# A change to a kernel

A Trainium2 kernel in Tile for eight cores. Each change is traced through the code before it is run; then its result is given, and at the end why.

## The inputs

From the reference program:

~~~python
D_MODEL = 1024
BATCH = 1
SEQ = 512
DEPTH = 1
CHUNK = 64
D_RNN = 1024
RNN_BLOCKS = 16
RNN_BLOCK_DIM = D_RNN // RNN_BLOCKS
CONV_WIDTH = 4
LRU_C = 8.0
N_HEADS = 16
N_KV_HEADS = 4
HEAD_DIM = 64
D_ATTN = N_HEADS * HEAD_DIM
D_KV = N_KV_HEADS * HEAD_DIM
IDX_HEADS = 8
IDX_DIM = 64
TOPK_MAX = 256
D_FF = 4 * D_MODEL
N_BRANCHES = 2
EPS = 1e-6
SPLITS = (D_RNN, D_RNN, D_ATTN, D_KV, D_KV, IDX_HEADS * IDX_DIM, IDX_DIM, IDX_HEADS, N_BRANCHES * D_MODEL)
D_IN = D_RNN + D_RNN + D_ATTN + D_KV + D_KV + IDX_HEADS * IDX_DIM + IDX_DIM + IDX_HEADS + N_BRANCHES * D_MODEL
kernel_name = "hybrid_rglru_dsa_block"
_drawn_inputs = setup_float32
def setup_float32(seed: int = 0) -> dict:
    key = jax.random.key(0)
    ks = jax.random.split(key, 24)
    f32 = jnp.float32
    def nrm(k, shape, scale):
        return jax.random.normal(k, shape, f32) * scale
    a0 = jax.random.uniform(ks[9], (DEPTH, D_RNN), f32, 0.9, 0.999) ** (1.0 / LRU_C)
    rg_lambda = jnp.log(a0) - jnp.log1p(-a0)
    return {
        "x": nrm(ks[0], (BATCH, SEQ, D_MODEL), 1.0),
        "norm1_w": 1.0 + nrm(ks[1], (DEPTH, D_MODEL), 0.02),
        "w_in": nrm(ks[2], (DEPTH, D_MODEL, D_IN), D_MODEL ** -0.5),
        "conv_w": nrm(ks[3], (DEPTH, CONV_WIDTH, D_RNN), CONV_WIDTH ** -0.5),
        "conv_b": nrm(ks[4], (DEPTH, D_RNN), 0.02),
        "rg_wa": nrm(ks[5], (DEPTH, RNN_BLOCKS, RNN_BLOCK_DIM, RNN_BLOCK_DIM), RNN_BLOCK_DIM ** -0.5),
        "rg_ba": nrm(ks[6], (DEPTH, D_RNN), 0.02),
        "rg_wx": nrm(ks[7], (DEPTH, RNN_BLOCKS, RNN_BLOCK_DIM, RNN_BLOCK_DIM), RNN_BLOCK_DIM ** -0.5),
        "rg_bx": nrm(ks[8], (DEPTH, D_RNN), 0.02),
        "rg_lambda": rg_lambda,
        "q_norm_w": 1.0 + nrm(ks[10], (DEPTH, HEAD_DIM), 0.02),
        "k_norm_w": 1.0 + nrm(ks[11], (DEPTH, HEAD_DIM), 0.02),
        "idx_k_norm_w": 1.0 + nrm(ks[12], (DEPTH, IDX_DIM), 0.02),
        "w_o_rnn": nrm(ks[13], (DEPTH, D_RNN, D_MODEL), D_RNN ** -0.5),
        "w_o_attn": nrm(ks[14], (DEPTH, D_ATTN, D_MODEL), D_ATTN ** -0.5),
        "gate_b": nrm(ks[15], (DEPTH, N_BRANCHES, D_MODEL), 0.02),
        "w_out": nrm(ks[16], (DEPTH, D_MODEL, D_MODEL), D_MODEL ** -0.5),
        "norm2_w": 1.0 + nrm(ks[17], (DEPTH, D_MODEL), 0.02),
        "w_ff_in": nrm(ks[18], (DEPTH, D_MODEL, D_FF), D_MODEL ** -0.5),
        "w_ff_out": nrm(ks[19], (DEPTH, D_FF, D_MODEL), D_FF ** -0.5),
    }
def setup_float32(seed=0):
    import zlib
    import numpy as np
    out = dict(_drawn_inputs(seed))
    spreads = {}
    factors = {'norm1_w': 4.131,
     'rg_ba': 8.0,
     'rg_bx': 8.0,
     'q_norm_w': 8.0,
     'k_norm_w': 8.0,
     'idx_k_norm_w': 7.249,
     'gate_b': 8.0,
     'norm2_w': 9.116}
    for name, (base, spread) in spreads.items():
        noise = np.random.default_rng([zlib.crc32(name.encode()), seed]).standard_normal(out[name].shape)
        drawn = base * np.exp(spread * noise) if base else spread * noise
        out[name] = __import__('jax').numpy.asarray(drawn.astype(out[name].dtype))
    for name, factor in factors.items():
        out[name] = (out[name] * factor).astype(out[name].dtype)
    return out
def setup_inputs():
    return {k: jnp.asarray(v).astype(jnp.bfloat16) for k, v in setup_float32(0).items()}
~~~

## The kernel

This version passes the check below. Parts that the changes do not touch are left out, as marked.

~~~python
import ml_dtypes
import numpy as np
import concourse.bass as bass
from concourse import mybir
from concourse.kernels.custom_comms.mesh import (
    tile_mesh_allgather_device, tile_mesh_alltoall_device, tile_mesh_einops_device)
BF = mybir.dt.bfloat16
F32 = mybir.dt.float32
ACT = mybir.ActivationFunctionType
ALU = mybir.AluOpType
AX = mybir.AxisListType
CORES = ("core_a", "core_b", "hbm")
GROUPS = [list(range(8))]
EPS = 1e-6
def input_shard_spec():
    return {
        "x": (None, CORES, None),
        "conv_w": (None, None, CORES),
        "conv_b": (None, CORES),
        "rg_wa": (None, CORES, None, None),
        "rg_ba": (None, CORES),
        "rg_wx": (None, CORES, None, None),
# ... lines 23 to 27 left out
    }
def _constants():
    ident = np.eye(128, dtype=np.float32)
    misc = np.kron(np.eye(16), np.full((4, 4), 1.0 / 1024)).astype(np.float32)
    sel = np.zeros((128, 4, 64), np.float32)
    for rt in range(128):
        for f in range(4):
            sel[rt, f, (rt % 16) * 4 + f] = 1.0
    key = np.arange(512)
    vis = np.zeros((8, 512), np.float32)
    for c in range(8):
        vis[c] = np.where(key < 64 * (c + 1), -key * 1e-20, -1e30)
    return ident.astype(ml_dtypes.bfloat16), misc, vis, sel.reshape(128, 256).astype(ml_dtypes.bfloat16)
def kernel(tc, ins, outs):
# ... lines 42 to 45 left out
    d_misc = nc.inline_tensor(misc_np, name="c_misc")
    d_sel = nc.inline_tensor(sel_np, name="c_sel")
    d_vis = nc.inline_tensor(vis_np, name="c_vis")
    w_in = ins["w_in"][0]
    def gather(dst, src, pattern, stream):
        tile_mesh_allgather_device(tc, dst, src, pattern, replica_groups=GROUPS, stream=stream)
    with (
# ... lines 53 to 58 left out
    ):
        def P(shape, dt=F32, tag="a", bufs=None):
            return psp.tile(shape, dt, name="ps_" + tag, tag=tag, bufs=bufs or {"a": 5, "t": 2, "acc": 1}[tag])
        def ins_of(i):
            return i.ins if hasattr(i, "ins") else i
        def after(i, on, why):
            tc.add_manual_dep(ins_of(i), ins_of(on).name,
                              mybir.DependencyInfo(mybir.DependencyClass.Sync, mybir.DependencyReason.DATA), reason=why)
        def kp(src):
            return src.rearrange("(k p) c -> p k c", p=128)
        xo = act.tile([64, 1024], BF, name="xo", tag="xo")
        nc.sync.dma_start(out=xo[:], in_=ins["x"][0])
        vecA = cst.tile([16, 128], BF, name="vecA")
        nc.vector.memset(vecA[:], 0.0)
        nc.scalar.dma_start(out=vecA[0:8, :], in_=ins["norm1_w"][0].rearrange("(a b) -> a b", b=128))
        identb = cst.tile([128, 128], BF, name="identb")
# ... lines 75 to 77 left out
        w_ik = wts.tile([128, 8, 72], BF, name="w_ik")
        nc.sync.dma_start(out=w_ik[:], in_=kp(w_in[:, 4096:4168]))
        lamc = cst.tile([128, 1], BF, name="lamc")
        nc.scalar.dma_start(out=lamc[:], in_=ins["rg_lambda"][:].rearrange("o (p c) -> p (o c)", c=1))
        w_iq = [wts.tile([128, 8, 256], BF, name=f"w_iq{h}", tag=f"w_iq{h}") for h in range(2)]
        for hf in range(2):
            nc.sync.dma_start(out=w_iq[hf][:], in_=kp(w_in[:, 3584 + hf * 256:3840 + hf * 256]))
        w_kv = wts.tile([128, 8, 512], BF, name="w_kv", tag="s8a")
        nc.sync.dma_start(out=w_kv[:], in_=kp(w_in[:, 3072:3584]))
        vecB = cst.tile([32, 128], BF, name="vecB")
# ... lines 88 to 94 left out
        for r0, nm in ((18, "k_norm_w"), (19, "q_norm_w")):
# ... lines 96 to 99 left out
        vis = cst.tile([128, 256], F32, name="vis")
        for hf in range(2):
# ... lines 102 to 104 left out
        for nm in ("rg_wa", "rg_wx"):
            t = wts.tile([128, 128], BF, name="bd_" + nm)
# ... lines 107 to 110 left out
        ones = cst.tile([128, 1], F32, name="ones")
        nc.vector.memset(ones[:], 1.0)
        nhalf = cst.tile([128, 8], F32, name="nhalf")
        nc.vector.memset(nhalf[:], -0.5)
        zer = cst.tile([1, 640], BF, name="zer")
        nc.vector.memset(zer[:], 0.0)
        blk = cst.tile([128, 2], F32, name="blk")
# ... lines 118 to 120 left out
        lst = act.tile([128, 129], F32, name="lst")
        nc.vector.memset(lst[:, 0:1], 3.0e38)
        identf = cst.tile([128, 128], F32, name="identf")
        nc.vector.tensor_copy(identf[:], identb[:])
        foldm = cst.tile([128, 64], F32, name="foldm")
        nc.vector.tensor_tensor(foldm[:], identf[:, 0:64], identf[:, 64:128], ALU.add)
        wps = P([128, 512], tag="acc")
        def warm(n):
            for _ in range(n):
                nc.tensor.matmul(wps[:, 0:128], lhsT=identb[:], rhs=identb[:], start=True, stop=True)
        xps = P([128, 8, 64], BF, tag="t")
# ... lines 132 to 136 left out
        vt = cst.tile([128, 16], F32, name="vt")
        nc.vector.tensor_copy(vt[:], vps[:])
        nw1, iw_n = vt[:, 0:8], vt[:, 8:9]
        o32 = act.tile([128, 8, 64], F32, name="o32", tag="o32")
        oh = act.tile([128, 8, 64], BF, name="oh")
        ol = act.tile([128, 8, 64], BF, name="ol")
        nc.vector.tensor_tensor(o32[:], xps[:], nw1.unsqueeze(2).to_broadcast([128, 8, 64]), ALU.mult)
        nc.vector.tensor_copy(oh[:], o32[:])
        w_ikd = wts.tile([128, 8, 128], BF, name="w_ikd")
        for hf in range(2):
            nc.vector.tensor_copy(w_ikd[:, :, hf * 64:(hf + 1) * 64], w_ik[:, :, 0:64])
        nc.vector.tensor_tensor(ol[:], o32[:], oh[:], ALU.subtract)
        junk = wrk.tile([128, 1024], BF, name="junk", tag="raw")
        sso = act.tile([64, 1], F32, name="sso")
        nc.scalar.activation(junk[0:64, :], xo[:], ACT.Square, accum_out=sso[:])
        st2 = act.tile([64, 2], F32, name="st2")
        nc.vector.tensor_scalar(st2[:, 0:1], sso[:], 1.0 / 1024, EPS, ALU.mult, ALU.add)
        ep2 = act.tile([128, 1], F32, name="ep2")
# ... lines 155 to 160 left out
        sqk = act.tile([64, 64], F32, name="sqk")
        nc.scalar.activation(sqk[:], ikps[0:64, :], ACT.Square)
        ikw = act.tile([128, 64], F32, name="ikw")
        nc.vector.tensor_scalar(ikw[:], ikps[:], iw_n, None, ALU.mult)
        sps = P([64, 1])
        nc.tensor.matmul(sps[:], lhsT=sqk[:], rhs=blk[0:64, 0:1], start=True, stop=True)
        nc.vector.tensor_tensor(st2[:, 1:2], sps[:], ep2[0:64, :], ALU.add)
        rs2 = act.tile([64, 2], F32, name="rs2")
        nc.gpsimd.tensor_tensor(rs2[:], st2[:], nhalf[0:64, 0:2], ALU.pow)
        sp1 = act.tile([128, 4], F32, name="sp1")
        nc.scalar.activation(sp1[:, 0:1], lamc[:], ACT.Abs)
        nc.scalar.activation(sp1[:, 1:2], sp1[:, 0:1], ACT.Exp, scale=-1.0)
        nc.scalar.activation(sp1[:, 2:3], sp1[:, 1:2], ACT.Ln, bias=1.0)
        nc.scalar.activation(sp1[:, 1:2], sp1[:, 0:1], ACT.Exp, scale=-1.0)
        xoT = act.tile([128, 8, 64], BF, name="xoT")
        nc.scalar.copy(xoT[:], xps[:])
        iqps = [P([128, 2, 64], tag="t"), P([128, 2, 64])]
        def iq_cols(c):
            for n, (k, r) in enumerate([(k, r) for k in range(8) for r in (oh, ol)]):
                nc.tensor.matmul(iqps[c // 2][:, c % 2, :], lhsT=w_iq[c // 2][:, k, c % 2 * 128:c % 2 * 128 + 128],
                                 rhs=r[:, k, :], start=(n == 0), stop=(n == 15))
# ... lines 182 to 187 left out
        ik32 = act.tile([128, 64], F32, name="ik32")
        nc.vector.tensor_tensor(ik32[:], ikw[:], rob[1][:], ALU.mult)
        iko = act.tile([128, 2, 64], BF, name="iko")
        nc.vector.tensor_copy(iko[:, 0, :], ik32[:])
        e0last = nc.vector.tensor_tensor(iko[:, 1, :], ik32[:], iko[:, 0, :], ALU.subtract)
        ika = act.tile([128, 2, 512], BF, name="ika")
        gather(ika[:], iko[:], "R p a c -> S p a (R c)", "e0")
        robs = act.tile([128, 64], F32, name="robs")
        nc.scalar.copy(robs[:], rob[0][:])
        ho = act.tile([128, 8, 64], BF, name="ho")
        nc.vector.tensor_tensor(ho[:], o32[:], robs[:].unsqueeze(1).to_broadcast([128, 8, 64]), ALU.mult)
        hT = act.tile([128, 8, 512], BF, name="hT", tag="hT")
        gather(hT[:], ho[:], "R p k c -> S p k (R c)", "e0b")
        chain = []
        def wload(t, src, on=None):
            d = nc.sync.dma_start(out=t, in_=src)
            if len(chain) >= 3:
                after(d, chain[-3], "few loads in flight")
            if on is not None:
                after(d, on, "load order")
            chain.append(d)
        def wcol(name, off, n, on=None):
            t = wts.tile([128, 8, n], BF, name=name)
            wload(t[:], kp(w_in[:, bass.ds(pid * n + off, n)]), on)
            return t
        def wrows(name, src, kt, n, pieces, on=None, tag=None):
            t = wts.tile([128, kt, n], BF, name=name, tag=tag or name)
            z = kt // pieces
            for i in range(pieces):
                wload(t[:, i * z:(i + 1) * z, :], kp(src)[:, i * z:(i + 1) * z, :], on)
            return t
        w_rx = wcol("w_rx", 0, 128, e0last)
        w_q = [wrows(f"w_q{h}", w_in[:, 2048 + h * 512:2560 + h * 512], 8, 512, 2, e0last) for h in range(2)]
        w_rg = wcol("w_rg", 1024, 128)
        w_g = wcol("w_g", 4168, 256)
        w_oa = wrows("w_oa", ins["w_o_attn"][0], 8, 1024, 4)
        w_or = wrows("w_or", ins["w_o_rnn"][0], 8, 1024, 4)
        w_out = wrows("w_out", ins["w_out"][0], 8, 1024, 4)
        blk4 = cst.tile([64, 64], F32, name="blk4")
        wload(blk4[:], d_misc[:])
        sel = cst.tile([128, 4, 64], BF, name="sel")
        wload(sel[:].rearrange("p a b -> p (a b)"), d_sel[:])
        for c in range(1, 4):
            iq_cols(c)
        iqh = act.tile([128, 4, 64], BF, name="iqh")
        iql = act.tile([128, 4, 64], BF, name="iql")
        for h in range(2):
            hsl = slice(2 * h, 2 * h + 2)
            nc.scalar.copy(iqh[:, hsl, :], iqps[h][:])
            nc.vector.tensor_tensor(iql[:, hsl, :], iqps[h][:], iqh[:, hsl, :], ALU.subtract)
        accs = act.tile([128, 512], F32, name="accs", tag="accs")
        for j in range(4):
# ... lines 240 to 244 left out
            if j == 0:
                iwps = P([64, 8], tag="t")
                for n, (k, r) in enumerate([(k, r) for k in range(8) for r in (oh, ol)]):
                    nc.tensor.matmul(iwps[:], lhsT=r[:, k, :], rhs=w_ik[:, k, 64:72], start=(n == 0), stop=(n == 15))
                iw2 = act.tile([128, 4], F32, name="iw2")
                iwr = iwps[:].rearrange("p (j t) -> p j t", t=2)
                nc.vector.tensor_copy(iw2[0:64, :], iwr[:, :, 0])
                nc.vector.tensor_copy(iw2[64:128, :], iwr[:, :, 1])
                nc.vector.tensor_scalar(sp1[:, 3:4], lamc[:], -1.0, 0.0, ALU.mult, ALU.max)
                sp4 = act.tile([128, 2], F32, name="sp4")
                nc.vector.tensor_scalar(sp4[:, 0:1], sp1[:, 2:3], sp1[:, 3:4], 4.0, ALU.add, ALU.mult)
                nc.vector.tensor_scalar(sp4[:, 1:2], sp4[:, 0:1], -1.0, None, ALU.mult)
            if j == 1:
                vps2 = P([128, 32], BF, tag="t")
                nc.tensor.transpose(vps2[:], vecB[:], identb[0:32, 0:32])
                vtB = cst.tile([128, 32], F32, name="vtB")
                nc.scalar.copy(vtB[:], vps2[:])
                cw = vtB[:, 8:12]
                dg = cst.tile([128, 4, 128], BF, name="dg")
# ... lines 264 to 269 left out
            else:
                rl = wrk.tile([128, 512], F32, name="rl", tag="raw")
                nc.scalar.activation(rl[:], sp[:], ACT.Relu)
                nc.vector.scalar_tensor_tensor(accs[:], rl[:], iw2[:, j:j + 1], accs[:], ALU.mult, ALU.add)
        kvps = P([128, 2, 64], tag="t")
        for c in range(2):
            for n, (k, r) in enumerate([(k, r) for k in range(8) for r in (oh, ol)]):
                nc.tensor.matmul(kvps[:, c, :], lhsT=w_kv[:, k, c * 128:(c + 1) * 128], rhs=r[:, k, :],
                                 start=(n == 0), stop=(n == 15))
        cps = P([128, 256])
        for hf in range(2):
            nc.tensor.matmul(cps[hf * 64:(hf + 1) * 64, :], lhsT=foldm[:], rhs=accs[:, hf * 256:(hf + 1) * 256],
                             start=True, stop=True)
        sc = act.tile([128, 256], F32, name="sc")
        nc.vector.tensor_tensor(sc[:], cps[:], vis[:], ALU.add)
        wk = act.tile([128, 256], F32, name="wk")
        def rounds(lo, hi):
            for r in range(lo, hi):
                cur = sc if r == 0 else wk
                m8 = lst[:, 1 + 8 * r:9 + 8 * r]
                nc.vector.max(m8, cur[:])
                if r < 15:
                    nc.vector.match_replace(wk[:], m8, cur[:], -3.0e38)
        rounds(0, 11)
        nw2, cb, kw = vtB[:, 0:8], vtB[:, 12:13], vtB[:, 18:19]
        hb = cst.tile([128, 5], F32, name="hb")
        nc.gpsimd.tensor_scalar(hb[:], vtB[:, 13:18], 0.5, None, ALU.mult)
        qw = cst.tile([128, 1], F32, name="qw")
        nc.gpsimd.tensor_scalar(qw[:], vtB[:, 19:20], -0.125, None, ALU.mult)
        def sums(raw, nch, dup, nm):
            sq = act.tile([128, nch, 64], F32, name="sq" + nm, tag="n0" + nm)
            nc.scalar.activation(sq[:], raw[:], ACT.Square)
            n2 = 1 if dup else 2
            s_ps = P([128, nch // 2, n2], tag="t")
            for j in range(nch // 2):
                if dup:
                    nc.tensor.matmul(s_ps[:, j, :], lhsT=sq[0:64, 2 * j:2 * j + 2, :].rearrange("p a b -> p (a b)"),
                                     rhs=blk[0:64, 0:1], start=True, stop=True)
                else:
                    nc.tensor.matmul(s_ps[:, j, :], lhsT=sq[:, 2 * j:2 * j + 2, :].rearrange("p a b -> p (a b)"),
                                     rhs=blk[:], start=True, stop=True)
            f = act.tile([128, nch // 2 * n2], F32, name="f" + nm)
            nc.scalar.activation(f[:], s_ps[:].rearrange("p a b -> p (a b)"), ACT.Identity, bias=ep2[:, 0:1])
            fr = act.tile([128, nch // 2, n2], F32, name="fr" + nm)
            nc.gpsimd.tensor_tensor(fr[:].rearrange("p a b -> p (a b)"), f[:], nhalf[:, 0:nch // 2 * n2], ALU.pow)
            return fr
        def bcast(fr, nch, dup):
            b_ps = P([128, nch, 64])
            for j in range(nch // 2):
                dst = b_ps[:, 2 * j:2 * j + 2, :].rearrange("p a b -> p (a b)")
                if dup:
                    nc.tensor.matmul(dst, lhsT=fr[:, j, 0:1].to_broadcast([128, 128]), rhs=identf[:], start=True, stop=True)
                else:
                    for gl in range(2):
                        nc.tensor.matmul(dst[gl * 64:(gl + 1) * 64, :], lhsT=fr[:, j, gl:gl + 1].to_broadcast([128, 64]),
                                         rhs=identf[:], start=True, stop=True)
            return b_ps
        def qbcast(fr):
            return bcast(fr, 8, False)
        def apply(raw, fr, nch, dup, wvec, hi, lo, nm):
            b_ps = bcast(fr, nch, dup)
            bs = act.tile([128, nch, 64], F32, name="bs" + nm, tag="n0" + nm)
            nc.scalar.activation(bs[:], b_ps[:], ACT.Copy, scale=wvec)
            n32 = act.tile([128, nch, 64], F32, name="n32" + nm)
            nc.gpsimd.tensor_tensor(n32[:], raw[:], bs[:], ALU.mult)
            nc.scalar.copy(hi, n32[:])
            return nc.gpsimd.tensor_tensor(lo, n32[:], hi, ALU.subtract)
        def proj(w, c=0):
            ps = P([128, 512])
            for k in range(8):
                nc.tensor.matmul(ps[:], lhsT=w[:, k, c * 128:(c + 1) * 128], rhs=hT[:, k, :], start=(k == 0), stop=(k == 7))
            return ps
        kraw = act.tile([128, 2, 2, 64], F32, name="kraw")
        for d in range(2):
            for e in range(2):
                nc.scalar.copy(kraw[d * 64:(d + 1) * 64, :, e, :], kvps[e * 64:(e + 1) * 64, :, :])
        rps = proj(w_rx)
        kr4 = kraw[:].rearrange("p a b c -> p (a b) c")
        qraw = act.tile([128, 8, 64], F32, name="qraw", tag="qraw")
        def q_half(hf):
            qps = P([128, 4, 64])
            for j in range(4):
                for n, (k, r) in enumerate([(k, r) for k in range(8) for r in (oh, ol)]):
                    nc.tensor.matmul(qps[:, j, :], lhsT=w_q[hf][:, k, j * 128:(j + 1) * 128],
                                     rhs=r[:, k, :], start=(n == 0), stop=(n == 15))
            return qps
        rx = act.tile([128, 515], BF, name="rx")
        nc.gpsimd.memset(rx[:, 0:3], 0.0)
        nc.scalar.copy(rx[:, 3:515], rps[:])
        qp0 = q_half(0)
        nc.scalar.copy(qraw[:, 0:4, :], qp0[:])
        frk = sums(kr4, 4, True, "k")
        vvps = P([128, 2, 64], tag="t")
        for c in range(2):
            for k in range(8):
                nc.tensor.matmul(vvps[:, c, :], lhsT=w_kv[:, k, 256 + c * 128:384 + c * 128], rhs=ho[:, k, :],
                                 start=(k == 0), stop=(k == 7))
        xcp = P([128, 512])
        for j in range(4):
            nc.tensor.matmul(xcp[:], lhsT=dg[:, j, :], rhs=rx[:, j:j + 512], start=(j == 0), stop=(j == 3))
        xcb = act.tile([128, 512], BF, name="xcb")
        nc.scalar.activation(xcb[:], xcp[:], ACT.Identity, bias=cb)
        vo = act.tile([128, 2, 64], BF, name="vo")
        nc.scalar.copy(vo[:], vvps[:])
        vT = act.tile([128, 2, 512], BF, name="vT")
        gather(vT[:], vo[:], "R p a c -> S p a (R c)", "e1v")
        qp1 = q_half(1)
        kvs = act.tile([128, 2, 4, 64], BF, name="kvs")
        apply(kr4, frk, 4, True, kw, kvs[:, 0], kvs[:, 1], "k")
        kva = act.tile([128, 8, 512], BF, name="kva")
        gather(kva[:], kvs[:].rearrange("p a b c -> p (a b) c"), "R p a c -> S p a (R c)", "e1k")
        nc.scalar.copy(qraw[:, 4:8, :], qp1[:])
        frq = sums(qraw, 8, False, "q")
        ths = []
        for b in range(2):
            ps = P([128, 512])
            nc.tensor.matmul(ps[:], lhsT=bd[b][:], rhs=xcb[:], start=True, stop=True)
            th = act.tile([128, 512], F32, name=f"th{b}", tag=f"th{b}")
            nc.scalar.activation(th[:], ps[:], ACT.Tanh, bias=hb[:, b:b + 1], scale=0.5)
            ths.append(th)
        ga = act.tile([128, 512], F32, name="ga", tag="ga")
        nc.scalar.activation(ga[:], ths[0][:], ACT.Exp, scale=sp4[:, 1:2], bias=sp4[:, 1:2])
        gt = act.tile([128, 512], F32, name="gt", tag="gt")
        nc.scalar.activation(gt[:], ths[0][:], ACT.Tanh, scale=sp4[:, 0:1], bias=sp4[:, 0:1])
        g1 = act.tile([128, 512], F32, name="g1", tag="g1")
        nc.scalar.activation(g1[:], ga[:], ACT.Square)
        ix = act.tile([128, 512], F32, name="ix")
        nc.vector.scalar_tensor_tensor(ix[:], ths[1][:], 1.0, xcb[:], ALU.add, ALU.mult)
        rounds(11, 13)
        nc.vector.scalar_tensor_tensor(g1[:], g1[:], 1.0, gt[:], ALU.add, ALU.mult)
        rounds(13, 16)
        a2a = act.tile([128, 8, 3, 64], BF, name="a2a")
        gps = proj(w_rg)
        qh = act.tile([128, 8, 64], BF, name="qh")
        ql = act.tile([128, 8, 64], BF, name="ql")
        sq_ps = qbcast(frq)
        gate = act.tile([128, 512], F32, name="gate")
        nc.scalar.copy(gate[:], gps[:])
        x2 = act.tile([128, 512], F32, name="x2")
        nc.scalar.activation(x2[:], gps[:], ACT.Square)
        gp0 = proj(w_g, 0)
        bsq = act.tile([128, 8, 64], F32, name="bsq", tag="n0q")
        nc.scalar.activation(bsq[:], sq_ps[:], ACT.Copy, scale=qw[:, 0:1])
        n32q = act.tile([128, 8, 64], F32, name="n32q")
        nc.gpsimd.tensor_tensor(n32q[:], qraw[:], bsq[:], ALU.mult)
        gp1 = proj(w_g, 1)
        for b, ps in enumerate((gp0, gp1)):
            t = wrk.tile([128, 512], F32, name="gth", tag="raw")
            nc.scalar.activation(t[:], ps[:], ACT.Tanh, bias=hb[:, 3 + b:4 + b], scale=0.5)
            if b == 0:
                nc.scalar.copy(qh[:], n32q[:])
                nc.gpsimd.tensor_tensor(ql[:], n32q[:], qh[:], ALU.subtract)
            nc.gpsimd.tensor_scalar(a2a[:, :, 1 + b, :], t[:].rearrange("p (s t) -> p s t", s=8), 0.5, 0.5, ALU.mult, ALU.add)
        nc.scalar.activation(g1[:], g1[:], ACT.Sqrt, scale=1.0 / 16)
        nc.gpsimd.tensor_tensor(ix[:], ix[:], g1[:], ALU.mult)
        nc.gpsimd.tensor_scalar(x2[:], x2[:], 0.044715, 1.0, ALU.mult, ALU.add)
        nc.gpsimd.tensor_tensor(x2[:], x2[:], gate[:], ALU.mult)
        vps3 = P([128, 4, 2, 128], BF, tag="t")
        for c in range(2):
            for i in range(4):
                nc.tensor.transpose(vps3[:, i, c, :], vT[:, c, i * 128:(i + 1) * 128], identb[:])
        vk = act.tile([128, 4, 4, 64], BF, name="vk")
        LG = ["o32", "accs", "qraw", "n0q", "xo"]
        lgs = []
        def logits(j):
            g = j // 2
            sp = P([128, 512])
            for n, (a, b) in enumerate(((qh, 0), (qh, 4), (ql, 0))):
                for gl in range(2):
                    sl = slice(gl * 64, (gl + 1) * 64)
                    nc.tensor.matmul(sp[sl, :], lhsT=a[sl, j, :], rhs=kva[sl, b + g, :], start=(n == 0), stop=(n == 2))
            if j < 5:
                lg = act.tile([128, 512], F32, name=f"lg{j}", tag=LG[j])
                nc.scalar.copy(lg[:], sp[:])
                lgs.append(lg)
            else:
                lgs.append(sp)
        for j in range(5):
            logits(j)
            if j == 1:
                nc.scalar.copy(vk[:].rearrange("p a b c -> p (a b c)"), vps3[:].rearrange("p a b c -> p (a b c)"))
        nc.scalar.activation(x2[:], x2[:], ACT.Tanh, scale=0.7978845608028654)
        lb = act.tile([64, 129], F32, name="lb")
        nc.vector.tensor_copy(lb[:], lst[64:128, :])
        mn = act.tile([64, 129], F32, name="mn")
        nc.vector.tensor_tensor(mn[:], lst[0:64, :], lb[:, ::-1], ALU.min)
        thr = act.tile([128, 1], F32, name="thr")
        nc.vector.tensor_reduce(thr[0:64, :], mn[:], AX.X, ALU.max)
        nc.vector.tensor_scalar(thr[64:128, :], thr[0:64, :], -1.0e29, None, ALU.max)
        nc.vector.tensor_scalar(thr[0:64, :], thr[0:64, :], -1.0e29, None, ALU.max)
        mask = act.tile([128, 512], BF, name="mask")
# ... lines 461 to 471 left out
        def s_max(j):
            nm = wrk.tile([128, 1], F32, name="nm", bufs=4)
            ml = wrk.tile([128, 512], F32, name="ml", bufs=2)
            nc.vector.tensor_tensor_reduce(ml[:], lgs[j][:], mask[:], op0=ALU.add, op1=ALU.min, scale=1.0, scalar=3.0e38,
                                           accum_out=nm[:])
            st[j].update(nm=nm, ml=ml)
        def s_exp(j):
            pe = wrk.tile([128, 512], BF, name="pe", bufs=3)
            den = wrk.tile([128, 1], F32, name="den", bufs=4)
            nc.scalar.activation(pe[:], st[j]["ml"][:], ACT.Exp, bias=st[j]["nm"][:, 0:1], scale=-1.0, accum_out=den[:])
            st[j].update(pe=pe, den=den)
        def s_norm(j):
            rd = wrk.tile([128, 1], F32, name="rd", bufs=4)
            nc.vector.reciprocal(rd[:], st[j]["den"][:])
            pb = wrk.tile([128, 512], BF, name="pb", bufs=3)
            nc.vector.tensor_scalar(pb[:], st[j]["pe"][:], rd[:, 0:1], None, ALU.mult)
            st[j]["pb"] = pb
        def s_tr(j):
            tps = P([128, 4, 128], BF, tag="t")
            for t in range(4):
                nc.tensor.transpose(tps[:, t, :], st[j]["pb"][:, t * 128:(t + 1) * 128], identb[:])
            st[j]["tps"] = tps
        def s_pv(j):
            ops2 = P([128, 64])
            for gl in range(2):
                sl = slice(gl * 64, (gl + 1) * 64)
                for t in range(4):
                    nc.tensor.matmul(ops2[sl, :], lhsT=vk[:, t, j // 2, :], rhs=st[j]["pT"][:, t, sl],
                                     start=(t == 0), stop=(t == 3))
            st[j]["o"] = ops2
        def s_ot(j):
            ops2 = st[j]["o"]
            oT = wrk.tile([128, 64], BF, name="oT", bufs=3)
            nc.vector.tensor_copy(oT[:], ops2[:])
            st[j]["oT"] = oT
        def s_wo(j):
            for c in range(8):
                nc.tensor.matmul(pap[:, c, :], lhsT=w_oa[:, j, c * 128:(c + 1) * 128], rhs=st[j]["oT"][:], start=False, stop=False)
        hs = act.tile([128, 512], F32, name="hs", tag="th0")
        a2r = act.tile([128, 8, 3, 64], BF, name="a2r")
        mr = act.tile([128, 8, 64], F32, name="mr", tag="th1")
        def s_pT(j):
            pT = wrk.tile([128, 4, 128], BF, name="pT", bufs=3)
            nc.scalar.copy(pT[:], st[j]["tps"][:])
            st[j]["pT"] = pT
        s_max(0)
        for i in range(12):
            if i < 8:
                s_exp(i)
            if 2 <= i < 10:
                s_pT(i - 2)
                s_pv(i - 2)
            if 1 <= i < 9:
                s_norm(i - 1)
            if i + 1 < 8:
                s_max(i + 1)
            if 3 <= i < 11:
                s_ot(i - 3)
            if 1 <= i < 9:
                s_tr(i - 1)
            if i == 0:
                nc.vector.tensor_tensor_scan(hs[:], ga[:], ix[:], 0.0, ALU.mult, ALU.add)
                nc.vector.scalar_tensor_tensor(x2[:], x2[:], 1.0, gate[:], ALU.add, ALU.mult)
                nc.gpsimd.tensor_tensor(a2a[:, :, 0, :], hs[:].rearrange("p (s t) -> p s t", s=8),
                                        x2[:].rearrange("p (s t) -> p s t", s=8), ALU.mult)
                tile_mesh_alltoall_device(tc, a2r[:].rearrange("p r a b -> p r (a b)"),
                                          a2a[:].rearrange("p r a b -> p r (a b)"), replica_groups=GROUPS, stream="e2")
            if i == 5:
                prp = P([128, 8, 64])
# ... lines 541 to 548 left out
            if 4 <= i < 12:
                s_wo(i - 4)
        nc.tensor.matmul(papf, lhsT=zer[:, 0:128], rhs=zer[:, 128:640], start=False, stop=True)
        w_f1 = wrows("w_f1", ins["w_ff_in"][0], 8, 512, 2, None, "s8a")
        oph = []
        for h in range(2):
            op = P([128, 4, 64])
            nc.tensor.matmul(op[:].rearrange("p a b -> p (a b)"), lhsT=identb[:],
                             rhs=xoT[:, h * 4:(h + 1) * 4, :].rearrange("p a b -> p (a b)"), start=True, stop=False)
            oph.append(op)
        mgs = []
        for h in range(2):
            hsl = slice(h * 4, (h + 1) * 4)
            ma = act.tile([128, 4, 64], F32, name=f"ma{h}")
            nc.vector.tensor_tensor(ma[:].rearrange("p (r i) t -> p r i t", i=2), pap[:, hsl, :].rearrange("p (r i) t -> p r i t", i=2),
                                    a2r[:, 4 + 2 * h:6 + 2 * h, 1:3, :], ALU.mult)
            mg = act.tile([128, 4, 64], BF, name=f"mg{h}")
            nc.vector.tensor_tensor(mg[:], mr[:, hsl, :], ma[:], ALU.add)
            mgs.append(mg)
        x1p = act.tile([128, 2, 256], F32, name="x1p", tag="ga")
        h2a = []
        for kh in range(2):
            for h in range(2):
# ... lines 572 to 575 left out
                if kh == 1:
                    nc.tensor.matmul(oph[h][:].rearrange("p a b -> p (a b)"), lhsT=zer[:, 0:128], rhs=zer[:, 128:384],
                                     start=False, stop=True)
                    x1w = act.tile([128, 4, 64], BF, name=f"x1w{h}")
                    nc.vector.tensor_tensor(x1w[:], oph[h][:], nw2[:, h * 4:(h + 1) * 4].unsqueeze(2).to_broadcast([128, 4, 64]),
                                            ALU.mult)
                    ha = wts.tile([128, 4, 512], BF, name=f"h2a{h}", tag=f"w_iq{h}")
                    gather(ha[:], x1w[:], "R p k c -> S p k (R c)", f"e3{h}")
                    h2a.append(ha)
        w_f2 = wrows("w_f2", ins["w_ff_out"][0], 4, 1024, 2, None, "w_q0")
        for h in range(2):
            for par in range(2):
                nc.scalar.copy(x1p[:, par, :].rearrange("p (t f) -> p f t", f=4)[:, 2 * h:2 * h + 2, :], oph[h][:, par::2, :])
        x1t = act.tile([64, 4, 2, 128], F32, name="x1t", tag="g1")
        for par in range(2):
# ... lines 591 to 594 left out
        sq4 = act.tile([64, 4], F32, name="sq4")
        for c in range(4):
            jk = wrk.tile([64, 256], F32, name="jk", bufs=1)
            nc.scalar.activation(jk[:], x1t[:, c].rearrange("p a b -> p (a b)"), ACT.Square, accum_out=sq4[:, c:c + 1])
        ff = [act.tile([128, 512], BF, name=f"ff{f}") for f in range(4)]
# ... lines 600 to 606 left out
        for f in range(4):
            for hh in range(2):
                hc = slice(hh * 256, (hh + 1) * 256)
                rl = wrk.tile([128, 256], BF, name="frl")
                nc.scalar.activation(rl[:], fps[f][:, hc], ACT.Relu)
                nc.vector.tensor_tensor(ff[f][:, hc], rl[:], rl[:], ALU.mult)
        alls = wts.tile([64, 4, 8, 256], BF, name="alls", tag="w_oa")
        outv = out[0].rearrange("(r c t) (f n) -> c t f r n", r=8, c=4, f=4)
        recvs = []
        rcvs = wts.tile([128, 4, 1024], BF, name="rcvs", tag="w_q1")
        def finish(c):
            sp = P([64, 256], tag="t")
            for f in range(4):
                nc.tensor.matmul(sp[:], lhsT=sel[:, f, :], rhs=recvs[c][:, f * 256:(f + 1) * 256], start=(f == 0), stop=(f == 3))
            fin = act.tile([64, 256], BF, name=f"fin{c}")
            nc.vector.scalar_tensor_tensor(fin[:], sp[:], r22[:, c:c + 1], x1t[:, c].rearrange("p a b -> p (a b)"),
                                           ALU.mult, ALU.add)
            gather(alls[:, c], fin[:], "R p n -> S p R n", f"ag{c}")
            nc.sync.dma_start(out=outv[c].rearrange("t f r n -> (t f) r n"), in_=alls[:, c])
        for c in range(4):
            part = act.tile([128, 1024], BF, name=f"part{c}", tag=LG[c])
# ... lines 628 to 642 left out
            if c == 0:
                m2p = P([64, 4], tag="acc")
                nc.tensor.matmul(m2p[:], lhsT=blk4[:], rhs=sq4[:], start=True, stop=True)
                m2 = act.tile([64, 4], F32, name="m2")
                nc.vector.tensor_scalar(m2[:], m2p[:], EPS, None, ALU.add)
                r22 = act.tile([64, 4], F32, name="r22")
                nc.vector.reciprocal(r22[:], m2[:])
            if c:
                finish(c - 1)
        finish(3)
~~~

## The check

Each version is built for the chip and then run in the instruction-level simulator with its race detector on. The run must end, and the outputs must be finite and agree with the reference within bounds. A version can fail by a data race, a semaphore race, a deadlock, NaN or inf, wrong values, a read of memory that it has not written, or a refusal by the build. The simulator fills memory that was never written with NaN and refuses most reads of bytes that still belong to an earlier tile. Tile gives a tile its slot at its first write; tiles of one tag take their slots in the order in which the code first writes them, while other ready work may be reordered; a deadlock over slots is found when the kernel is built.

## Change 1, to the kernel above

~~~diff
--- before.py
+++ after.py
@@ -167,13 +167,6 @@
         nc.vector.tensor_tensor(st2[:, 1:2], sps[:], ep2[0:64, :], ALU.add)
         rs2 = act.tile([64, 2], F32, name="rs2")
         nc.gpsimd.tensor_tensor(rs2[:], st2[:], nhalf[0:64, 0:2], ALU.pow)
-        sp1 = act.tile([128, 4], F32, name="sp1")
-        nc.scalar.activation(sp1[:, 0:1], lamc[:], ACT.Abs)
-        nc.scalar.activation(sp1[:, 1:2], sp1[:, 0:1], ACT.Exp, scale=-1.0)
-        nc.scalar.activation(sp1[:, 2:3], sp1[:, 1:2], ACT.Ln, bias=1.0)
-        nc.scalar.activation(sp1[:, 1:2], sp1[:, 0:1], ACT.Exp, scale=-1.0)
-        xoT = act.tile([128, 8, 64], BF, name="xoT")
-        nc.scalar.copy(xoT[:], xps[:])
         iqps = [P([128, 2, 64], tag="t"), P([128, 2, 64])]
         def iq_cols(c):
             for n, (k, r) in enumerate([(k, r) for k in range(8) for r in (oh, ol)]):
@@ -223,10 +216,12 @@
         w_oa = wrows("w_oa", ins["w_o_attn"][0], 8, 1024, 4)
         w_or = wrows("w_or", ins["w_o_rnn"][0], 8, 1024, 4)
         w_out = wrows("w_out", ins["w_out"][0], 8, 1024, 4)
+        w_f1 = wrows("w_f1", ins["w_ff_in"][0], 8, 512, 2, None, "s8a")
+        w_f2 = wrows("w_f2", ins["w_ff_out"][0], 4, 1024, 2, None, "w_q0")
         blk4 = cst.tile([64, 64], F32, name="blk4")
-        wload(blk4[:], d_misc[:])
+        nc.gpsimd.dma_start(out=blk4[:], in_=d_misc[:])
         sel = cst.tile([128, 4, 64], BF, name="sel")
-        wload(sel[:].rearrange("p a b -> p (a b)"), d_sel[:])
+        nc.gpsimd.dma_start(out=sel[:].rearrange("p a b -> p (a b)"), in_=d_sel[:])
         for c in range(1, 4):
             iq_cols(c)
         iqh = act.tile([128, 4, 64], BF, name="iqh")
@@ -250,10 +245,6 @@
                 iwr = iwps[:].rearrange("p (j t) -> p j t", t=2)
                 nc.vector.tensor_copy(iw2[0:64, :], iwr[:, :, 0])
                 nc.vector.tensor_copy(iw2[64:128, :], iwr[:, :, 1])
-                nc.vector.tensor_scalar(sp1[:, 3:4], lamc[:], -1.0, 0.0, ALU.mult, ALU.max)
-                sp4 = act.tile([128, 2], F32, name="sp4")
-                nc.vector.tensor_scalar(sp4[:, 0:1], sp1[:, 2:3], sp1[:, 3:4], 4.0, ALU.add, ALU.mult)
-                nc.vector.tensor_scalar(sp4[:, 1:2], sp4[:, 0:1], -1.0, None, ALU.mult)
             if j == 1:
                 vps2 = P([128, 32], BF, tag="t")
                 nc.tensor.transpose(vps2[:], vecB[:], identb[0:32, 0:32])
@@ -276,10 +267,16 @@
             for n, (k, r) in enumerate([(k, r) for k in range(8) for r in (oh, ol)]):
                 nc.tensor.matmul(kvps[:, c, :], lhsT=w_kv[:, k, c * 128:(c + 1) * 128], rhs=r[:, k, :],
                                  start=(n == 0), stop=(n == 15))
+        rps = P([128, 512])
+        def rx_mm(lo, hi):
+            for k in range(lo, hi):
+                nc.tensor.matmul(rps[:], lhsT=w_rx[:, k, :], rhs=hT[:, k, :], start=(k == 0), stop=(k == 7))
+        rx_mm(0, 2)
         cps = P([128, 256])
         for hf in range(2):
             nc.tensor.matmul(cps[hf * 64:(hf + 1) * 64, :], lhsT=foldm[:], rhs=accs[:, hf * 256:(hf + 1) * 256],
                              start=True, stop=True)
+        rx_mm(2, 8)
         sc = act.tile([128, 256], F32, name="sc")
         nc.vector.tensor_tensor(sc[:], cps[:], vis[:], ALU.add)
         wk = act.tile([128, 256], F32, name="wk")
@@ -290,7 +287,7 @@
                 nc.vector.max(m8, cur[:])
                 if r < 15:
                     nc.vector.match_replace(wk[:], m8, cur[:], -3.0e38)
-        rounds(0, 11)
+        rounds(0, 12)
         nw2, cb, kw = vtB[:, 0:8], vtB[:, 12:13], vtB[:, 18:19]
         hb = cst.tile([128, 5], F32, name="hb")
         nc.gpsimd.tensor_scalar(hb[:], vtB[:, 13:18], 0.5, None, ALU.mult)
@@ -313,9 +310,9 @@
             fr = act.tile([128, nch // 2, n2], F32, name="fr" + nm)
             nc.gpsimd.tensor_tensor(fr[:].rearrange("p a b -> p (a b)"), f[:], nhalf[:, 0:nch // 2 * n2], ALU.pow)
             return fr
-        def bcast(fr, nch, dup):
-            b_ps = P([128, nch, 64])
-            for j in range(nch // 2):
+        def scaled_bcast(fr, dup, wvec, nm):
+            b_ps = P([128, 4, 64])
+            for j in range(2):
                 dst = b_ps[:, 2 * j:2 * j + 2, :].rearrange("p a b -> p (a b)")
                 if dup:
                     nc.tensor.matmul(dst, lhsT=fr[:, j, 0:1].to_broadcast([128, 128]), rhs=identf[:], start=True, stop=True)
@@ -323,17 +320,9 @@
                     for gl in range(2):
                         nc.tensor.matmul(dst[gl * 64:(gl + 1) * 64, :], lhsT=fr[:, j, gl:gl + 1].to_broadcast([128, 64]),
                                          rhs=identf[:], start=True, stop=True)
-            return b_ps
-        def qbcast(fr):
-            return bcast(fr, 8, False)
-        def apply(raw, fr, nch, dup, wvec, hi, lo, nm):
-            b_ps = bcast(fr, nch, dup)
-            bs = act.tile([128, nch, 64], F32, name="bs" + nm, tag="n0" + nm)
+            bs = act.tile([128, 4, 64], F32, name="bs" + nm, tag="n0" + nm)
             nc.scalar.activation(bs[:], b_ps[:], ACT.Copy, scale=wvec)
-            n32 = act.tile([128, nch, 64], F32, name="n32" + nm)
-            nc.gpsimd.tensor_tensor(n32[:], raw[:], bs[:], ALU.mult)
-            nc.scalar.copy(hi, n32[:])
-            return nc.gpsimd.tensor_tensor(lo, n32[:], hi, ALU.subtract)
+            return bs
         def proj(w, c=0):
             ps = P([128, 512])
             for k in range(8):
@@ -343,7 +332,6 @@
         for d in range(2):
             for e in range(2):
                 nc.scalar.copy(kraw[d * 64:(d + 1) * 64, :, e, :], kvps[e * 64:(e + 1) * 64, :, :])
-        rps = proj(w_rx)
         kr4 = kraw[:].rearrange("p a b c -> p (a b) c")
         qraw = act.tile([128, 8, 64], F32, name="qraw", tag="qraw")
         def q_half(hf):
@@ -353,33 +341,59 @@
                     nc.tensor.matmul(qps[:, j, :], lhsT=w_q[hf][:, k, j * 128:(j + 1) * 128],
                                      rhs=r[:, k, :], start=(n == 0), stop=(n == 15))
             return qps
+        frk = sums(kr4, 4, True, "k")
+        sp1 = act.tile([128, 4], F32, name="sp1")
+        nc.scalar.activation(sp1[:, 0:1], lamc[:], ACT.Abs)
+        nc.scalar.activation(sp1[:, 1:2], sp1[:, 0:1], ACT.Exp, scale=-1.0)
+        nc.scalar.activation(sp1[:, 2:3], sp1[:, 1:2], ACT.Ln, bias=1.0)
+        nc.scalar.activation(sp1[:, 1:2], sp1[:, 0:1], ACT.Exp, scale=-1.0)
+        nc.vector.tensor_scalar(sp1[:, 3:4], lamc[:], -1.0, 0.0, ALU.mult, ALU.max)
+        sp4 = act.tile([128, 2], F32, name="sp4")
+        nc.vector.tensor_scalar(sp4[:, 0:1], sp1[:, 2:3], sp1[:, 3:4], 4.0, ALU.add, ALU.mult)
+        nc.vector.tensor_scalar(sp4[:, 1:2], sp4[:, 0:1], -1.0, None, ALU.mult)
         rx = act.tile([128, 515], BF, name="rx")
         nc.gpsimd.memset(rx[:, 0:3], 0.0)
         nc.scalar.copy(rx[:, 3:515], rps[:])
-        qp0 = q_half(0)
-        nc.scalar.copy(qraw[:, 0:4, :], qp0[:])
-        frk = sums(kr4, 4, True, "k")
+        qps0, qps1 = P([128, 4, 64]), P([128, 4, 64])
+        def q_cols(hf, ps, js):
+            for j in js:
+                for n, (k, r) in enumerate([(k, r) for k in range(8) for r in (oh, ol)]):
+                    nc.tensor.matmul(ps[:, j, :], lhsT=w_q[hf][:, k, j * 128:(j + 1) * 128],
+                                     rhs=r[:, k, :], start=(n == 0), stop=(n == 15))
+        q_cols(0, qps0, (0, 1))
+        kvs = act.tile([128, 2, 4, 64], BF, name="kvs")
+        kbs = scaled_bcast(frk, True, kw, "k")
+        n32k = act.tile([128, 4, 64], F32, name="n32k")
+        nc.gpsimd.tensor_tensor(n32k[:], kr4, kbs[:], ALU.mult)
+        q_cols(0, qps0, (2, 3))
+        nc.scalar.copy(kvs[:, 0], n32k[:])
+        nc.gpsimd.tensor_tensor(kvs[:, 1], n32k[:], kvs[:, 0], ALU.subtract)
+        kva = act.tile([128, 8, 512], BF, name="kva")
+        gather(kva[:], kvs[:].rearrange("p a b c -> p (a b) c"), "R p a c -> S p a (R c)", "e1k")
+        nc.scalar.copy(qraw[:, 0:4, :], qps0[:])
         vvps = P([128, 2, 64], tag="t")
         for c in range(2):
             for k in range(8):
                 nc.tensor.matmul(vvps[:, c, :], lhsT=w_kv[:, k, 256 + c * 128:384 + c * 128], rhs=ho[:, k, :],
                                  start=(k == 0), stop=(k == 7))
-        xcp = P([128, 512])
-        for j in range(4):
-            nc.tensor.matmul(xcp[:], lhsT=dg[:, j, :], rhs=rx[:, j:j + 512], start=(j == 0), stop=(j == 3))
-        xcb = act.tile([128, 512], BF, name="xcb")
-        nc.scalar.activation(xcb[:], xcp[:], ACT.Identity, bias=cb)
+        frq0 = sums(qraw[:, 0:4, :], 4, False, "q0")
         vo = act.tile([128, 2, 64], BF, name="vo")
         nc.scalar.copy(vo[:], vvps[:])
         vT = act.tile([128, 2, 512], BF, name="vT")
         gather(vT[:], vo[:], "R p a c -> S p a (R c)", "e1v")
-        qp1 = q_half(1)
-        kvs = act.tile([128, 2, 4, 64], BF, name="kvs")
-        apply(kr4, frk, 4, True, kw, kvs[:, 0], kvs[:, 1], "k")
-        kva = act.tile([128, 8, 512], BF, name="kva")
-        gather(kva[:], kvs[:].rearrange("p a b c -> p (a b) c"), "R p a c -> S p a (R c)", "e1k")
-        nc.scalar.copy(qraw[:, 4:8, :], qp1[:])
-        frq = sums(qraw, 8, False, "q")
+        q_cols(1, qps1, range(4))
+        nc.scalar.copy(qraw[:, 4:8, :], qps1[:])
+        xcp = P([128, 512])
+        for j in range(4):
+            nc.tensor.matmul(xcp[:], lhsT=dg[:, j, :], rhs=rx[:, j:j + 512], start=(j == 0), stop=(j == 3))
+        frq1 = sums(qraw[:, 4:8, :], 4, False, "q1")
+        xcb = act.tile([128, 512], BF, name="xcb")
+        nc.scalar.activation(xcb[:], xcp[:], ACT.Identity, bias=cb)
+        qh = act.tile([128, 8, 64], BF, name="qh")
+        ql = act.tile([128, 8, 64], BF, name="ql")
+        n32q = act.tile([128, 8, 64], F32, name="n32q")
+        qb0 = scaled_bcast(frq0, False, qw[:, 0:1], "q0")
+        nc.gpsimd.tensor_tensor(n32q[:, 0:4, :], qraw[:, 0:4, :], qb0[:], ALU.mult)
         ths = []
         for b in range(2):
             ps = P([128, 512])
@@ -387,49 +401,38 @@
             th = act.tile([128, 512], F32, name=f"th{b}", tag=f"th{b}")
             nc.scalar.activation(th[:], ps[:], ACT.Tanh, bias=hb[:, b:b + 1], scale=0.5)
             ths.append(th)
+            if b == 0:
+                nc.scalar.copy(qh[:, 0:4, :], n32q[:, 0:4, :])
+                nc.gpsimd.tensor_tensor(ql[:, 0:4, :], n32q[:, 0:4, :], qh[:, 0:4, :], ALU.subtract)
+        qb1 = scaled_bcast(frq1, False, qw[:, 0:1], "q1")
+        nc.gpsimd.tensor_tensor(n32q[:, 4:8, :], qraw[:, 4:8, :], qb1[:], ALU.mult)
         ga = act.tile([128, 512], F32, name="ga", tag="ga")
         nc.scalar.activation(ga[:], ths[0][:], ACT.Exp, scale=sp4[:, 1:2], bias=sp4[:, 1:2])
         gt = act.tile([128, 512], F32, name="gt", tag="gt")
         nc.scalar.activation(gt[:], ths[0][:], ACT.Tanh, scale=sp4[:, 0:1], bias=sp4[:, 0:1])
+        nc.scalar.copy(qh[:, 4:8, :], n32q[:, 4:8, :])
+        nc.gpsimd.tensor_tensor(ql[:, 4:8, :], n32q[:, 4:8, :], qh[:, 4:8, :], ALU.subtract)
         g1 = act.tile([128, 512], F32, name="g1", tag="g1")
         nc.scalar.activation(g1[:], ga[:], ACT.Square)
-        ix = act.tile([128, 512], F32, name="ix")
-        nc.vector.scalar_tensor_tensor(ix[:], ths[1][:], 1.0, xcb[:], ALU.add, ALU.mult)
-        rounds(11, 13)
-        nc.vector.scalar_tensor_tensor(g1[:], g1[:], 1.0, gt[:], ALU.add, ALU.mult)
-        rounds(13, 16)
-        a2a = act.tile([128, 8, 3, 64], BF, name="a2a")
         gps = proj(w_rg)
-        qh = act.tile([128, 8, 64], BF, name="qh")
-        ql = act.tile([128, 8, 64], BF, name="ql")
-        sq_ps = qbcast(frq)
         gate = act.tile([128, 512], F32, name="gate")
         nc.scalar.copy(gate[:], gps[:])
         x2 = act.tile([128, 512], F32, name="x2")
         nc.scalar.activation(x2[:], gps[:], ACT.Square)
-        gp0 = proj(w_g, 0)
-        bsq = act.tile([128, 8, 64], F32, name="bsq", tag="n0q")
-        nc.scalar.activation(bsq[:], sq_ps[:], ACT.Copy, scale=qw[:, 0:1])
-        n32q = act.tile([128, 8, 64], F32, name="n32q")
-        nc.gpsimd.tensor_tensor(n32q[:], qraw[:], bsq[:], ALU.mult)
-        gp1 = proj(w_g, 1)
-        for b, ps in enumerate((gp0, gp1)):
-            t = wrk.tile([128, 512], F32, name="gth", tag="raw")
-            nc.scalar.activation(t[:], ps[:], ACT.Tanh, bias=hb[:, 3 + b:4 + b], scale=0.5)
-            if b == 0:
-                nc.scalar.copy(qh[:], n32q[:])
-                nc.gpsimd.tensor_tensor(ql[:], n32q[:], qh[:], ALU.subtract)
-            nc.gpsimd.tensor_scalar(a2a[:, :, 1 + b, :], t[:].rearrange("p (s t) -> p s t", s=8), 0.5, 0.5, ALU.mult, ALU.add)
-        nc.scalar.activation(g1[:], g1[:], ACT.Sqrt, scale=1.0 / 16)
-        nc.gpsimd.tensor_tensor(ix[:], ix[:], g1[:], ALU.mult)
+        ix = act.tile([128, 512], F32, name="ix")
+        nc.vector.scalar_tensor_tensor(ix[:], ths[1][:], 1.0, xcb[:], ALU.add, ALU.mult)
+        rounds(12, 14)
+        nc.vector.scalar_tensor_tensor(g1[:], g1[:], 1.0, gt[:], ALU.add, ALU.mult)
+        rounds(14, 16)
         nc.gpsimd.tensor_scalar(x2[:], x2[:], 0.044715, 1.0, ALU.mult, ALU.add)
         nc.gpsimd.tensor_tensor(x2[:], x2[:], gate[:], ALU.mult)
+        a2a = act.tile([128, 8, 3, 64], BF, name="a2a")
         vps3 = P([128, 4, 2, 128], BF, tag="t")
         for c in range(2):
             for i in range(4):
                 nc.tensor.transpose(vps3[:, i, c, :], vT[:, c, i * 128:(i + 1) * 128], identb[:])
         vk = act.tile([128, 4, 4, 64], BF, name="vk")
-        LG = ["o32", "accs", "qraw", "n0q", "xo"]
+        LG = ["o32", "accs", "qraw", "lg3", "xo"]
         lgs = []
         def logits(j):
             g = j // 2
@@ -444,11 +447,21 @@
                 lgs.append(lg)
             else:
                 lgs.append(sp)
-        for j in range(5):
+        def g_gate(b):
+            ps = proj(w_g, b)
+            t = wrk.tile([128, 512], F32, name="gth", tag="raw")
+            nc.scalar.activation(t[:], ps[:], ACT.Tanh, bias=hb[:, 3 + b:4 + b], scale=0.5)
+            nc.gpsimd.tensor_scalar(a2a[:, :, 1 + b, :], t[:].rearrange("p (s t) -> p s t", s=8), 0.5, 0.5, ALU.mult, ALU.add)
+        g_gate(0)
+        logits(0)
+        logits(1)
+        nc.scalar.activation(x2[:], x2[:], ACT.Tanh, scale=0.7978845608028654)
+        nc.scalar.copy(vk[:].rearrange("p a b c -> p (a b c)"), vps3[:].rearrange("p a b c -> p (a b c)"))
+        g_gate(1)
+        nc.scalar.activation(g1[:], g1[:], ACT.Sqrt, scale=1.0 / 16)
+        nc.gpsimd.tensor_tensor(ix[:], ix[:], g1[:], ALU.mult)
+        for j in range(2, 5):
             logits(j)
-            if j == 1:
-                nc.scalar.copy(vk[:].rearrange("p a b c -> p (a b c)"), vps3[:].rearrange("p a b c -> p (a b c)"))
-        nc.scalar.activation(x2[:], x2[:], ACT.Tanh, scale=0.7978845608028654)
         lb = act.tile([64, 129], F32, name="lb")
         nc.vector.tensor_copy(lb[:], lst[64:128, :])
         mn = act.tile([64, 129], F32, name="mn")
@@ -520,7 +533,6 @@
                 s_exp(i)
             if 2 <= i < 10:
                 s_pT(i - 2)
-                s_pv(i - 2)
             if 1 <= i < 9:
                 s_norm(i - 1)
             if i + 1 < 8:
@@ -529,6 +541,8 @@
                 s_ot(i - 3)
             if 1 <= i < 9:
                 s_tr(i - 1)
+            if 2 <= i < 10:
+                s_pv(i - 2)
             if i == 0:
                 nc.vector.tensor_tensor_scan(hs[:], ga[:], ix[:], 0.0, ALU.mult, ALU.add)
                 nc.vector.scalar_tensor_tensor(x2[:], x2[:], 1.0, gate[:], ALU.add, ALU.mult)
@@ -549,7 +563,8 @@
             if 4 <= i < 12:
                 s_wo(i - 4)
         nc.tensor.matmul(papf, lhsT=zer[:, 0:128], rhs=zer[:, 128:640], start=False, stop=True)
-        w_f1 = wrows("w_f1", ins["w_ff_in"][0], 8, 512, 2, None, "s8a")
+        xoT = act.tile([128, 8, 64], BF, name="xoT")
+        nc.scalar.copy(xoT[:], xps[:])
         oph = []
         for h in range(2):
             op = P([128, 4, 64])
@@ -582,7 +597,6 @@
                     ha = wts.tile([128, 4, 512], BF, name=f"h2a{h}", tag=f"w_iq{h}")
                     gather(ha[:], x1w[:], "R p k c -> S p k (R c)", f"e3{h}")
                     h2a.append(ha)
-        w_f2 = wrows("w_f2", ins["w_ff_out"][0], 4, 1024, 2, None, "w_q0")
         for h in range(2):
             for par in range(2):
                 nc.scalar.copy(x1p[:, par, :].rearrange("p (t f) -> p f t", f=4)[:, 2 * h:2 * h + 2, :], oph[h][:, par::2, :])
@@ -647,6 +661,7 @@
                 nc.vector.tensor_scalar(m2[:], m2p[:], EPS, None, ALU.add)
                 r22 = act.tile([64, 4], F32, name="r22")
                 nc.vector.reciprocal(r22[:], m2[:])
-            if c:
-                finish(c - 1)
-        finish(3)
+            if c == 2:
+                finish(0)
+        for c in range(1, 4):
+            finish(c)
~~~

### Trace

1. Hunks in order.
 - `sp1` and `xoT` leave the early part.
 - `w_f1` (tag `s8a`) and `w_f2` (tag `w_q0`) join the load chain before `blk4`; `blk4` and `sel` go to the gpsimd queue.
 - The `sp1[:, 3:4]`/`sp4` lines leave the `j == 0` branch.
 - `rps` (PSUM tag `a`) is filled in two parts around `cps`.
 - Rounds split 12/2/2.
 - `bcast`/`apply` become `scaled_bcast` on 4 chunks.
 - The k, q and v stretch is reordered; `e1k` goes out before `e1v`; q is handled in halves, with tags `n0q0` and `n0q1`.
 - `LG[3]` becomes `lg3`; the `w_g` gates and logits interleave.
 - `s_pv` moves behind `s_tr`; `xoT` is copied after the attention loop.
 - `finish` is delayed.

2. Does the late `xoT` copy leave `xps` holding one of the two `t` banks until a deadlock? `xps` is last read by `nc.scalar.copy(xoT[:], xps[:])`, now after `nc.tensor.matmul(papf, ...)`. Printed `t` tiles in between: `iqps[0]`, `iwps`, `vps2`, `kvps`, the k `s_ps`, `vvps`, the q0 and q1 `s_ps`, `vps3`, and eight `tps`. With one bank left, each would need the preceding one released:
 - `iqps[0]` is read out by `iqh`/`iql`, which need only `iq_cols`.
 - `iwps` goes through the `iw2` copies, `vps2` through `vtB`, `kvps` through `kraw`.
 - The q0 `s_ps` is written before the `vo` copy in code, but that copy needs only `vvps`.
 - `tps(1)` follows the `s_pT(0)` read.
 None of these release readers needs a later `t` tile. If slots turned in strict rotation, the third tile would want `xps` released. The copy to `xoT` has `xps` as its only input and a fresh SBUF tile as output, so it is ready early and can be taken ahead of its printed place. No cycle either way; only time is at stake.

3. Can `xps` lose its contents before that copy? Its release depends on every accessor, `xoT` included, so no new tile gets the bank first. A `first_mm` clears bits only in its own bank.

4. Do the early `w_f1`/`w_f2` loads overwrite live weights? `w_f1` shares `s8a` with `w_kv`, which is read later by the `kvps` and `vvps` matmuls. `w_f2` shares `w_q0`, read by `q_cols(0, qps0, ...)`. Both are traced readers, so the writes wait for release. Bytes: `w_f1` 8*512*2 = 8192 against `w_kv` 8192; `w_f2` 4*1024*2 = 8192 against 8192.

5. Does that wait close a loop through `chain`? The first `w_f1` piece waits on `chain[-3]`, a `w_out` piece; the second likewise; the first `w_f2` piece waits on the last `w_out` piece. The readers that must release `w_kv` and `w_q0` need `oh`, `ol`, `ho` and weights loaded earlier in the chain. With `blk4` and `sel` taken out of the chain, nothing later in `chain` sits behind `w_f2`. The output DMA on sync comes after the FFN in any case. The chain is acyclic.

6. `blk4` and `sel` on the gpsimd queue: destination and source dtypes match (`d_misc` float32 to F32, `d_sel` bfloat16 to BF), and the Trainium skill's DMA page allows plain copies from that queue. `blk4` is first read by `m2p`, `sel` in `finish`; both are tracked.

7. `rps`: k=0 has start, k=0,1 run, then `cps`, then k=2..7 with stop at 7. Does the start of `cps` clear the bits of `rps`? The Trainium skill's PSUM page limits the clear to the bank of the output; `rps` is 2048 bytes, one whole bank, and `cps` is another tile. The sum survives.

8. Slots of tag `a` (5), by first write: `rps`, `cps`, `qps0`, k broadcast, `qps1`, `xcp`, q0 broadcast, two `th` tiles, q1 broadcast, `gps`. `qps1` is created early but written after the k broadcast, and order follows writes. `xcp`, sixth, can take a bank freed by `rps`, whose reader `rx` needs only `rps`. The q0 broadcast can take the bank of `cps`, freed by `sc`; the first `th` can take that of `qps0`, freed by the `qraw` copy. None depends forwards.

9. Values of the q halves. `sums(qraw[:, 0:4, :], 4, False, "q0")` gives `s_ps` [128,2,2], `f` [128,4], `nhalf[:, 0:4]`. For j=0 it covers chunks 0,1; for j=1 chunks 2,3; the second half covers 4..7. `scaled_bcast` rebuilds the same pairs with `fr[:, j, gl:gl + 1]`, which is the old 8-chunk loop cut in two. `n32q`, `qh` and `ql` are written for 0:4 and 4:8, so `logits` j=0..7 finds all columns. The `q_cols` groups run one after another within a bank, each finished before the next start, so no open sum is cleared. gpsimd operands (`kr4`, `kbs`, `qb0`, `qb1`) are all SBUF.

10. K and V: `kvs[:, 0]` is copied, then `kvs[:, 1]` subtracts it, then `e1k` sends; both are written before the gather reads. `vT` and `kva` have own tags. The two streams swap order alike on all cores, under distinct stream names.

11. `sp1`/`sp4`: `Abs`, `Exp`, `Ln`, then column 3, then `sp4`, all before `ga` and `gt`. `ga` is later read by the scan. `Ln` reads column 1 before the second `Exp` rewrites it, and that is a tracked hazard.

12. Rounds 0..11, 12..13, 14..15 are each done once; `lst` columns 1..128 fill before `lb`. `x2` runs Square, scale, product, Tanh in that order; `g1` gets its product before Sqrt, and `ix` multiplies after it. `a2a` is created before `g_gate(0)`.

13. Attention loop: at i=2, `s_pT(0)`, `s_norm(1)`, `s_max(3)`, `s_tr(1)`, `s_pv(0)`; at i=3 `s_ot(0)` finds `st[0]["o"]`, and `s_wo(0)` comes at i=4. At i=5, `s_ot(2)`, `s_pv(3)`, then `prp`: logits tiles not yet consumed, `ops2` and `prp` fit in five. At i=9, `s_pv(7)` follows `s_pT(7)`; i=10 `s_ot(7)`; i=11 `s_wo(7)`.

14. `finish(0)` runs at c=2, with `r22` set at c=0 and `recvs[0]` appended in the part left out; c=1..3 afterwards. `LG[0..3]` give four separate 2048-byte slots for `part`, `lg3` included.

15. Space: `n0q` 2048 becomes 1024+1024; `lg3` adds 2048, plus small `f`/`fr` tiles. Printed tiles, not summed exactly, are put at roughly 206,000 bytes with the `raw` buffer count guessed, against about 208 KiB. The left-out lines keep the total from being formed exactly, and about 2 KiB is small growth.

16. Weighing. Nothing printed gives a race or an unwritten read. The riskiest access is `xoT` reading `xps` at the far end of a two-bank tag; it closes because that copy depends on `xps` alone and is ready early. The next is the early `w_f1` load, closed by the release of `w_kv` on its last reader. The remaining doubts are slot handling and total space. The forecast is that the version passes.

Verdict before the run: it passes the check (chance of passing: 80 in 100).

### Result

The version deadlocked.

~~~text
concourse.bass_interp.DeadlockException: Deadlock detected!
Tile rcvs_1501 (needed by I-1517, InstRemoteDMABroadcastHostgenTriggerAnt from custom_comms/mesh.py::135) is waiting for a slot of tag 'w_q1' of pool 'wts' (bufs=1); all of that tag's slots are held by w_q1_300.
Tile ps_t_661 (needed by I-662, InstMatmult from kernel.py::306) is waiting for a slot of tag 't' of pool 'ps' (bufs=2); all of that tag's slots are held by ps_t_169, ps_t_642.
Tile alls_1500 (needed by I-1577, InstRemoteDMABroadcastHostgenTriggerAnt from custom_comms/mesh.py::135) is waiting for a slot of tag 'w_oa' of pool 'wts' (bufs=1); all of that tag's slots are held by w_oa_307.
If the tiles on a line above must be live at the same time, raise bufs= for their tag or give some of them another tag.
Core 0, ins I-663, InstMatmult from kernel.py::306 deadlocked waiting for instruction I-662, InstMatmult from kernel.py::306 to start in instruction I-663
Core 0, ins I-665, InstActivation from kernel.py::309 deadlocked waiting for instruction I-663, InstMatmult from kernel.py::306 to complete in instruction I-665
Core 0, ins I-665, InstActivation from kernel.py::309 deadlocked waiting for instruction I-662, InstMatmult from kernel.py::306 to complete in instruction I-665
Core 0, ins I-667, InstTensorTensor from kernel.py::311 deadlocked waiting for instruction I-665, InstActivation from kernel.py::309 to complete in instruction I-667
Core 0, ins I-669, InstTensorCopy from kernel.py::381 deadlocked waiting for instruction I-665, InstActivation from kernel.py::309 to start in instruction I-669
Core 0, ins I-676, InstRemoteDMABroadcastHostgenTriggerAnt from custom_comms/mesh.py::144 deadlocked waiting for instruction I-669, InstTensorCopy from kernel.py::381 to complete in instruction I-676
Core 0, ins I-677, InstRemoteWaitInc from custom_comms/mesh.py::156 deadlocked waiting for instruction I-676, InstRemoteDMABroadcastHostgenTriggerAnt from custom_comms/mesh.py::144 to complete in instruction I-677
[cut]
~~~

## Trying a fix

The message, cut at its end, says `ps_t_661` (I-662, line 306, the q0 `s_ps` of `sums`) finds both `t` slots held by `ps_t_169`, which by its place is `xps`, and `ps_t_642`, `vvps`. I-665, the `f` activation, waits for I-662; I-669, the `vo` copy that would release `vvps`, stands behind I-665 on ScalarE. The copy that releases `xps` stands later still on ScalarE, after the attention loop, so nothing frees a slot. The moved `xoT` copy set it off. The `rcvs` and `alls` lines wait behind this. A repair must release `xps` before the q0 sums. Moving only the `vo` copy would leave one slot for the whole attention loop. The copy after `rx` still stays late, since the message shows every earlier `t` tile placed.

~~~diff
--- before.py
+++ after.py
@@ -355,4 +355,6 @@
         nc.gpsimd.memset(rx[:, 0:3], 0.0)
         nc.scalar.copy(rx[:, 3:515], rps[:])
+        xoT = act.tile([128, 8, 64], BF, name="xoT")
+        nc.scalar.copy(xoT[:], xps[:])
         qps0, qps1 = P([128, 4, 64]), P([128, 4, 64])
         def q_cols(hf, ps, js):
@@ -564,6 +566,4 @@
                 s_wo(i - 4)
         nc.tensor.matmul(papf, lhsT=zer[:, 0:128], rhs=zer[:, 128:640], start=False, stop=True)
-        xoT = act.tile([128, 8, 64], BF, name="xoT")
-        nc.scalar.copy(xoT[:], xps[:])
         oph = []
         for h in range(2):
~~~

The `xoT` copy now precedes the q0 `f` on ScalarE and needs only `xps`, so q0 `s_ps` gets a slot while `vvps` holds the other. From there the tag has both banks, as in the passing version. `xoT` has its own tag and keeps its size, so no space is added. What remains is a second fault hidden behind the first: tag `a` in the logits and `finish` stretches, partly left out, or a race in the reordered sends. The printed order shows none. Chance of passing: 76 in 100.

The patched version passed the check.

The run confirms that the `xoT` copy behind the `rx` copy removes the deadlock and that no second fault stood behind it in the check; the patched version was not run on a chip. The patch cures the fault for the check. It gives up only the copy's place behind the attention loop. Moving the `vo` copy above the q0 `sums` is another place to mend, untested and with one slot still held by `xps`. So the sentence before the patch that a repair must release `xps` before the q0 sums is too strict.

## Why change 1 failed

When a tile's first write finds every slot of its tag held, at least one holder must have its freeing readers ordered neither behind that write nor behind work that needs it. The rule follows from the tag's slot count and the order that the message shows on one engine. Before the change `xps` was released early, and the `vo` copy stood ahead of the q `sums`, so either protected these lines.

On a chip. The build stops while the instructions are being ordered, so no program exists and nothing reaches a chip.

The trace in hindsight. Step 2 went wrong. It reached the exact pair: "The q0 `s_ps` is written before the `vo` copy in code, but that copy needs only `vvps`". It assumed that an instruction whose data is ready is taken ahead of earlier ones on its engine, and the same for `xoT`: "it is ready early and can be taken ahead of its printed place". The failing build did not do that reordering: in its message I-669 waits for I-665 to start.

Counting in code order would have shown it: one free slot, `vvps` written, the next `t` write in `sums`, and on ScalarE `f`, which reads that write, ahead of the reader of `vvps`.

Step 16 repeats the false closure. Step 15's total of "roughly 206,000 bytes" rests on a guessed buffer count, is some thousands of bytes too low and closes nothing; the patched version's pass shows that the tiles fit. Steps 5 and 8 hold: neither the load chain nor tag `a` had a cycle.

To carry over. When a change moves a tile's last reader, or moves another tile's first write ahead of it, count the slots left in the tag. Then check, in code order on each engine, that each first write which finds them all held has a holder whose freeing readers stand behind neither that write nor work that needs it. Do not rely on the scheduler to hoist that reader.
